# A change to a kernel

A Trainium2 kernel in raw Bass. Each change is traced through the code before it is run; then its result is given, and at the end why.

## The inputs

From the reference program:

~~~python
D_MODEL = 1024
BATCH = 1
SEQ = 1024
DEPTH = 1
MIX_WIDTH = D_MODEL // 2
HG_KEY_DIM = 128
HG_HEADS = MIX_WIDTH // HG_KEY_DIM
HG_VAL_DIM = MIX_WIDTH // HG_HEADS
HG_KEY_WIDTH = HG_HEADS * HG_KEY_DIM
HG_WIDTH = HG_HEADS * HG_VAL_DIM
HG_CHUNK = 64
DIFF_HEAD_DIM = 64
DIFF_HEADS = MIX_WIDTH // (2 * DIFF_HEAD_DIM)
DIFF_QK_WIDTH = DIFF_HEADS * 2 * DIFF_HEAD_DIM
DIFF_V_WIDTH = DIFF_HEADS * 2 * DIFF_HEAD_DIM
Q_BLOCK = 128
IN_WIDTH = 2 * HG_KEY_WIDTH + 2 * HG_WIDTH + 2 * DIFF_QK_WIDTH + 2 * DIFF_V_WIDTH + 2 * D_MODEL
RMS_EPS = 1e-6
kernel_name = "hybrid_hgrn2_diffattn_gated_block"
_drawn_inputs = setup_inputs
def setup_inputs(seed: int = 0) -> dict:
    key = jax.random.key(seed)
    ks = jax.random.split(key, 20)
    f32 = jnp.float32
    n = lambda k, shape, s: jax.random.normal(k, shape, f32) * s
    return {
        "x": n(ks[0], (BATCH, SEQ, D_MODEL), 1.0),
        "c": n(ks[1], (BATCH, D_MODEL), 1.0),
        "w_ada": n(ks[2], (DEPTH, D_MODEL, 3 * D_MODEL), D_MODEL ** -0.5),
        "b_ada": n(ks[3], (DEPTH, 3 * D_MODEL), 0.01),
        "g_pre": 1.0 + n(ks[4], (DEPTH, D_MODEL), 0.02),
        "g_post": 1.0 + n(ks[5], (DEPTH, D_MODEL), 0.02),
        "w_in": n(ks[6], (DEPTH, D_MODEL, IN_WIDTH), D_MODEL ** -0.5),
        "lb_logits": n(ks[7], (DEPTH + 1, HG_KEY_WIDTH), 0.5),
        "hg_norm_gain": 1.0 + n(ks[8], (DEPTH, HG_WIDTH), 0.02),
        "lambda_q1": n(ks[9], (DEPTH, DIFF_HEAD_DIM), 0.1),
        "lambda_k1": n(ks[10], (DEPTH, DIFF_HEAD_DIM), 0.1),
        "lambda_q2": n(ks[11], (DEPTH, DIFF_HEAD_DIM), 0.1),
        "lambda_k2": n(ks[12], (DEPTH, DIFF_HEAD_DIM), 0.1),
        "diff_norm_gain": 1.0 + n(ks[13], (DEPTH, DIFF_V_WIDTH), 0.02),
        "w_branch_a": n(ks[14], (DEPTH, HG_WIDTH, D_MODEL), HG_WIDTH ** -0.5),
        "w_branch_b": n(ks[15], (DEPTH, DIFF_V_WIDTH, D_MODEL), DIFF_V_WIDTH ** -0.5),
        "w_out": n(ks[16], (DEPTH, D_MODEL, D_MODEL), D_MODEL ** -0.5),
    }
def setup_inputs(seed=0):
    import zlib
    import numpy as np
    out = dict(_drawn_inputs(seed))
    spreads = {}
    factors = {'b_ada': 3.826,
     'g_pre': 3.243,
     'g_post': 13.595,
     'hg_norm_gain': 31.342,
     'lambda_q1': 27.691,
     'lambda_k1': 41.558,
     'lambda_k2': 37.352,
     'diff_norm_gain': 38.007,
     'lambda_q2': 8.0}
    for name, (base, spread) in spreads.items():
        noise = np.random.default_rng([zlib.crc32(name.encode()), seed]).standard_normal(out[name].shape)
        drawn = base * np.exp(spread * noise) if base else spread * noise
        out[name] = __import__('jax').numpy.asarray(drawn.astype(out[name].dtype))
    for name, factor in factors.items():
        out[name] = (out[name] * factor).astype(out[name].dtype)
    return out
~~~

## The kernel

This version passes the check below. Parts that the changes do not touch are left out, as marked.

~~~python
from contextlib import ExitStack
import numpy as np
import concourse.bass as bass
from concourse import mybir
ALU = mybir.AluOpType
ACT = mybir.ActivationFunctionType
AX_X = mybir.AxisListType.X
F32 = mybir.dt.float32
F32R = mybir.dt.float32r
I32 = mybir.dt.int32
P = 128
D = 1024
S = 1024
KT = D // P
NT = S // P
HALF = 512
HEADS = 4
MIX = 512
LEVELS = [1, 2, 4, 8, 16, 32, 64]
EPS = 1e-6
# ... lines 21 to 25 left out
RS = 2.0 ** -12
OVER = P / (RS * 2.0 ** 128)
RS_HALF = 2.0 ** -6
SCRATCH = 1024
BASE = {"q": 0, "f": 512, "i": 1024, "hg": 1536, "dq": 2048, "dk": 2560, "dv": 3072, "dg": 3584,
        "ma": 4096, "mb": 5120}
PAIRS = [("f", "q"), ("i", "hg"), ("dv", "dq"), ("dk", "dg")]
GROUPS = 4 * (HEADS + 2)
# ... lines 34 to 39 stand in the diff
def tile_of(g, j):
    r, pair = divmod(g, 4)
    if r < HEADS:
        return PAIRS[pair][j], r
    return ("ma" if r == HEADS else "mb"), 2 * pair + j
def at_product(r, kind_pair, x):
    return PROD * (4 * r + kind_pair) + x
def use(n):
    return n - 6
def slot(v):
    return v % 4 if v < 8 else (v - 8) % 3
def ring_at(v):
    return v - 3 if v < 11 else v - 2
def high_on_act(g):
    return g >= 2
def act_highs(v):
    return v - use(2 * PROD)
def pool_highs(v):
    return v
def act_reads(n):
    return sum((m % PROD) in COPIED for m in range(n + 1))
def dve_reads(n):
    return sum((m % PROD) in ADDED for m in range(2 * PROD, n + 1))
# ... lines 63 to 77 left out
CLIPA_AT, SQA_AT, OVERA_AT, ROOTA_AT, FINA_AT = (58, 59), (59, 60), (63, 70), (73, 73), (75, 76)
GATEA_AT, MULA_AT = (25, 28), (26, 29)
GATEA_0, MULA_0 = (30, 33), (31, 34)
# ... lines 81 to 87 stand in the diff
    for h in range(HEADS):
        s = m - ROUND_SLOTS * (h + 1)
        for name, at in (("dvt", DVT_AT), ("ssb", SSB_AT)):
            out += [(name, h, z) for z in range(2) if s == at[z]]
        for p, i in enumerate(ROWS):
# ... lines 93 to 96 left out
            out += [("tr", h, 2 * i + half) for half, at in enumerate(TR_AT[p]) if s == at]
    for h in range(HEADS):
# ... lines 99 to 116 left out
    return sum(x[0] in names for x in ORDER[:AT[u]])
def y_act(u):
    return before(u, [k for k, e in BANK_Y.items() if e == "act"])
def y_dve(u):
    return before(u, [k for k, e in BANK_Y.items() if e == "dve"])
# ... lines 122 to 129 left out
def build(nc, x, c, w_ada, b_ada, g_pre, g_post, w_in, lb_logits, hg_norm_gain, lambda_q1, lambda_k1,
          lambda_q2, lambda_k2, diff_norm_gain, w_branch_a, w_branch_b, w_out, out):
    ctx = ExitStack()
    with ctx:
        BLOCK = 4096
        START = SCRATCH + 128
        def block_at(name, at, n=1, dt=F32, shape=None):
            return nc.alloc_sbuf_tensor_at(name, shape or [P, int(n * 1024)], dt, offset=START + int(at * BLOCK))
        b_hi = [block_at(f"b_hi{m}", 4 * m, 2, F32R) for m in range(PROD)]
        b_lo = [block_at(f"b_lo{m}", 4 * m + 2, 2, F32R) for m in range(PROD)]
        b_raw = [block_at(f"b_raw{m}", 4 * m + 2, 2) for m in range(PROD)]
# ... lines 141 to 149 left out
        w_hi = [block_at(f"w_hi{n}", 32 + n, 0.5, F32R) for n in range(4)]
        w_lo = [block_at(f"w_lo{n}", 32.5 + n, 0.5, F32R) for n in range(4)]
        w_sum = [block_at(f"w_sum{n}", 32.5 + n, 0.5) for n in range(3)]
# ... lines 153 to 175 left out
        vec_rows = block_at("vec_rows", 52, 1, F32, [P, P])
        lam_in = block_at("lam_in", 52.5, 0.5, F32, [P, 4, 64])
        ada_g = [block_at(f"ada_g{n}", 47 + n) for n in range(4)]
# ... lines 179 to 202 stand in the diff
            small_at[0] += 4 * ((n + 7) // 8 * 8)
            return t
        ident = small("ident", P)
        causal = small("causal", P)
        ones = small("ones", P)
# ... lines 208 to 227 left out
        ss_o, r_o, t_o = col(NT), col(NT), col(1)
        assert used[0] <= 256
        o_dram = [nc.dram_tensor(f"o_kept{b}", [HEADS, P, S], F32).ap() for b in "ab"]
        pj = [ctx.enter_context(nc.psum_tensor(f"pj{n}", [P, HALF], F32)) for n in range(2)]
        sp = ctx.enter_context(nc.psum_tensor("sp", [P, 2, 1024], F32))
        bx = ctx.enter_context(nc.psum_tensor("bx", [P, HALF], F32))
        by = ctx.enter_context(nc.psum_tensor("by", [P, HALF], F32))
        def sem(name):
            return ctx.enter_context(nc.semaphore(name))
# ... lines 237 to 259 left out
        s_t1, s_t2, s_t3, s_t4 = sem("s_t1"), sem("s_t2"), sem("s_t3"), sem("s_t4")
        s_bhi = [sem(f"s_bhi{m}") for m in range(PROD)]
        s_blo = [sem(f"s_blo{m}") for m in range(PROD)]
        s_wq = [[sem(f"s_wq{z}_{m}") for m in range(4)] for z in range(2)]
        s_whi = sem("s_whi")
        s_whj = sem("s_whj")
        s_wsum = sem("s_wsum")
        s_wlo = sem("s_wlo")
        s_first = sem("s_first")
        s_proj = sem("s_proj")
        s_pja = sem("s_pja")
        s_pjd = sem("s_pjd")
# ... lines 272 to 276 left out
        s_unit = {n: sem("s_u_" + n) for n in ("ssa", "pv", "tr", "ssb", "vt", "lev", "kt", "dvt", "st", "o", "br", "qk")}
# ... lines 278 to 295 left out
        s_olo = [sem(f"s_olo{b}") for b in "ab"]
        s_wb = [sem(f"s_wb{z}") for z in range(2)]
        s_wbhi = sem("s_wbhi")
# ... lines 299 to 321 stand in the diff
        x_v = x[0]
        out_v = out[0]
        nc_ok = nc.allow_non_contiguous_dma(reason="columns of small vectors")
        ctx.enter_context(nc_ok)
        block = ctx.enter_context(nc.Block())
        mod_bank = sp[:, 1, HALF:2 * HALF]
        br_banks = [by, bx, sp[:, 1, 0:HALF], sp[:, 1, HALF:2 * HALF]]
        first_banks = [[by[:, :], bx[:, :]], [pj[0][:, :], pj[1][:, :]],
                       [sp[:, 0, 0:HALF], sp[:, 0, HALF:2 * HALF]], [sp[:, 1, 0:HALF], mod_bank]]
        XT_BANKS = [0, 1, 2, 3, 4, 5, 6, 0, 4, 5, 6, 4, 5, 6, 4, 5]
        xt_bank = [[first_banks[j][th] for th in range(2) for j in range(4)][n] for n in XT_BANKS]
        def part(t, n):
            return t[:, n * HALF:(n + 1) * HALF]
        def home(g, j, half):
            name, n = tile_of(g, j)
# ... lines 337 to 342 stand in the diff
                eng.wait_ge(s_unit["dvt"], 2 * HEADS)
            elif e == 5:
                eng.wait_ge(s_unit["ssa"], 2 * HEADS)
            elif e in (3, 7):
                eng.wait_ge(s_oah, 2 * HEADS)
        @block.sync
        def _(sp_):
            def load_w(g):
                for m in range(4):
                    j, kh = divmod(m, 2)
# ... lines 353 to 356 left out
            def load_wb(m):
# ... lines 358 to 360 left out
                src = (w_branch_a if b == 0 else w_branch_b)[0].rearrange("(k p) n -> p k n", p=P)
# ... lines 362 to 384 left out
            for g in range(2, GROUPS):
# ... lines 386 to 400 left out
                if pair == 1 and 2 <= r <= HEADS + 1:
                    sp_.wait_ge(s_obh, 2 * (r - 1))
                    sp_.dma_start(o_dram[1][r - 2], ob[:, :]).then_inc(s_kept[1], 16)
            for b in range(2):
                sp_.wait_ge(s_kept[b], 16 * HEADS)
            sp_.wait_ge(s_wlo, use(PROD * (GROUPS - 1)))
            load_wb(0)
            load_wb(1)
            sp_.wait_ge(s_proj, use(STEPS - PROD + M1) + 1)
            for h in range(HEADS):
                sp_.dma_start(o_raw[0][h][:, :], o_dram[0][h]).then_inc(s_or[0], 16)
# ... lines 412 to 439 stand in the diff
        N_CONST = 10 + 2 + 6 + 6
        @block.gpsimd
        def _(pool):
            def select(view, pattern, base, mult, fill, op=ALU.is_ge):
                pool.affine_select(out=view, in_=view, compare_op=op, fill=fill, base=base,
                                   pattern=pattern, channel_multiplier=mult).then_inc(s_const, 1)
                done[0] += 1
            done = [0]
            for t, v in [(ident, 0.0), (causal, 0.0), (ones, 1.0)] + [(m, 1.0) for m in masks] + [(sc, 0.0)]:
                pool.memset(t[:, :], v).then_inc(s_const, 1)
                done[0] += 1
# ... lines 451 to 458 left out
            sums = [0]
# ... lines 460 to 465 left out
            def ring_free(v):
                if v >= 4:
                    pool.wait_ge(s_proj, ring_at(v))
# ... lines 469 to 485 left out
            def weights(g, m):
# ... lines 487 to 496 left out
                elif m == M6:
                    s2 = w_sum[slot(v)]
# ... lines 499 to 512 left out
            for v in range(8):
                kh, j = divmod(v, 4)
                ring_free(v)
                pool.wait_ge(s_wq[j // 2][2 * (j % 2) + kh], 16)
                split(v, 0, w_raw[j // 2][2 * (j % 2) + kh])
            first_sum(2)
            for g in range(2, GROUPS):
                for m in range(PROD):
                    weights(g, m)
                if g + 1 < GROUPS:
                    first_sum(g + 1)
            def wb_low(m):
                z = m % 2
                if m < 2:
                    pool.wait_ge(s_kept[0], 16 * HEADS)
# ... lines 528 to 551 stand in the diff
                name, h, n = u
                if name in BANK_X:
                    if x_act(u):
# ... lines 555 to 560 left out
                if name == "qk":
# ... lines 562 to 567 left out
                    for c0 in range(0, w, HALF):
                        c1_ = min(c0 + HALF, w)
                        for m in range(2):
                            rows = slice(64 * m, 64 * m + 64)
                            last = pe.matmul(sp[:, m, c0:c1_], dq[rows, i * P:(i + 1) * P], dk[rows, c0:c1_],
# ... lines 573 to 576 left out
                if name == "tr":
                    i, half = divmod(n, 2)
                    pe.wait_ge(s_comb, row_no(h, i) + 1)
                    for kk in range(4 * half, min(i + 1, 4 * half + 4)):
                        last = pe.transpose(bx[:, (kk % 4) * P:(kk % 4 + 1) * P], p0[i % 2][:, kk * P:(kk + 1) * P],
                                            ident[:, :])
                elif name == "pv":
                    i = n
                    pe.wait_ge(s_xa, x_act(("tr", h, 2 * i + (i >= 4))) + 1)
                    for kk in range(i + 1):
                        last = pe.matmul(by[:, 0:P], va_tok[:, kk * P:(kk + 1) * P], at[:, kk * P:(kk + 1) * P],
# ... lines 588 to 699 left out
            for j in range(4):
                if j == 3:
                    pe.wait_ge(s_mod, len(PIECES))
                for kk in range(4):
                    if j == 0:
                        pe.wait_ge(s_bl, 4 + kk + 1)
                    last = first_product(j, 0, 1, kk)
                last.then_inc(s_proj, 1)
            for j, th in ((0, 0), (1, 0), (0, 1), (1, 1)):
                pe.wait_ge(s_wlo, 5 + j)
                for kk in range(4):
                    if j == 0:
                        pe.wait_ge(s_bl, 8 + 4 * th + kk + 1)
                    last = first_product(j, 1, th, kk)
                last.then_inc(s_proj if th else s_first, 1)
            for n in range(16):
# ... lines 716 to 721 left out
                last = first_product(j, 1, th, kk)
                if kk == 3:
                    last.then_inc(s_proj if th else s_first, 1)
            def product(n, half):
                g, m = divmod(n, PROD)
                v = use(n)
                if half == 0:
                    if n in (2 * PROD, 2 * PROD + 1):
                        pe.wait_ge(s_pja, 4)
                    elif (n - 2) % PROD in COPIED:
                        pe.wait_ge(s_pja, act_reads(n - 2))
                    else:
                        pe.wait_ge(s_pjd, dve_reads(n - 2))
# ... lines 735 to 740 stand in the diff
                    bank, wh, wl = pj[n % 2], w_hi[slot(v)][:, ks], w_lo[slot(v)][:, ks]
                    pe.matmul(bank[:, :], wh, part(b_hi[m], kk), start=(fresh and kk == 0), stop=False, skip_group_check=True)
                    pe.matmul(bank[:, :], wh, part(b_lo[m], kk), start=False, stop=False, skip_group_check=True)
                    last = pe.matmul(bank[:, :], wl, part(b_hi[m], kk), start=False, stop=(kk == 3), skip_group_check=True)
                if half == 1:
                    last.then_inc(s_proj, 1)
            for m in range(4 * PROD, SLOTS):
                if m == 53:
                    pe.wait_ge(s_agd, KT)
                    for e in range(KT):
                        last = pe.matmul(bx[:, e:e + 1], acc_g[:, e * P:(e + 1) * P], ones[:, 0:1], start=True, stop=True)
# ... lines 752 to 757 left out
            def branch(n):
                b, mh = divmod(n, 2 * KT)
                m, half = divmod(mh, 2)
                bank = br_banks[n % 4]
# ... lines 762 to 772 left out
                for h in range(HEADS):
                    pe.wait_ge(s_olo[b], h + 1)
                    hs = slice(h * P, (h + 1) * P)
                    os_ = slice(h * S + half * HALF, h * S + (half + 1) * HALF)
                    pe.matmul(bank[:, :], wb_hi[z][:, hs], o_hi[b][:, os_], start=(h == 0), stop=False)
                    pe.matmul(bank[:, :], wb_hi[z][:, hs], o_lo[b][:, os_], start=False, stop=False)
                    last = pe.matmul(bank[:, :], wb_lo[z][:, hs], o_hi[b][:, os_], start=False, stop=(h == HEADS - 1))
                last.then_inc(s_unit["br"], 1)
            for n in range(4 * KT):
                branch(n)
                if n == 16:
                    pe.wait_ge(s_pja, act_reads(STEPS - 1))
                    pe.wait_ge(s_pjd, dve_reads(STEPS - 1))
                    for e in range(KT):
# ... lines 787 to 818 stand in the diff
            for v in (c, b_ada, g_pre, g_post, hg_norm_gain, diff_norm_gain, lb_logits):
                rows = v.rearrange("a (k p) -> (a k) p", p=P)
                act.dma_start(vec_rows[row:row + rows.shape[0], :], rows).then_inc(s_small, 16)
                row += rows.shape[0]
            def square(t):
# ... lines 824 to 826 left out
                act.activation(sq_x[:, :], x_in[:, t * D:(t + 1) * D], ACT.Square,
                               accum_out=ss_x[:, t:t + 1]).then_inc(s_ssx, 1)
# ... lines 829 to 840 left out
            def affine(e):
                kh, th, kk = e // 8, e // 4 % 2, e % 4
# ... lines 843 to 846 left out
            def block_high(e):
                kh, th, kk = e // 8, e // 4 % 2, e % 4
# ... lines 849 to 898 left out
            def sum_high(m, raw):
                act.activation(b_hi[m][:, :], raw[:, :], ACT.Copy).then_inc(s_bhi[m], 1)
            def event(n):
                g, m = divmod(n, PROD)
                r = g // 4
                if m not in COPIED:
                    return
                act.wait_ge(s_proj, use(n) + 1)
                bank = pj[n % 2]
                if m == M1:
                    if g > 2:
                        act.wait_ge(s_pjd, dve_reads(n - PROD + M7 - M1))
                    act.activation(snap_a[:, :], bank[:, :], ACT.Copy).then_inc(s_pja, 1)
                elif m == M6:
                    if g > 2:
                        act.wait_ge(s_pjd, dve_reads(n - PROD + M3 - M6))
                    act.activation(snap_b[:, :], bank[:, :], ACT.Copy).then_inc(s_pja, 1)
# ... lines 916 to 921 stand in the diff
                    if name == "q":
                        act.wait_ge(s_unit["o"], 2 * r)
                    elif name == "hg" and r:
                        act.wait_ge(s_oah, 2 * r)
                    elif name == "dq" and r:
                        act.wait_ge(s_unit["qk"], 16 * r)
                    elif name == "dq":
                        act.wait_ge(s_bl, 16)
                    elif name == "dg" and r:
                        act.wait_ge(s_obh, 2 * r)
                    elif name == "dg":
                        act.wait_ge(s_t3, 1)
                    elif name == "ma":
                        y_free(act, e)
                    elif name == "mb":
                        act.wait_ge(s_obh, 2 * HEADS)
                    act.activation(dst, bank[:, :], ACT.Sigmoid if name == "mb" else ACT.Copy).then_inc(s_pja, 1)
# ... lines 939 to 944 left out
            def forget(r, half):
# ... lines 946 to 951 left out
                else:
                    bank = first_banks[0][half]
# ... lines 954 to 1053 left out
            for m in range(2 * PROD, SLOTS + 2):
# ... lines 1055 to 1106 left out
                if m in SUM_HIGH_AT:
# ... lines 1108 to 1112 left out
                    elif e == M7:
                        act.wait_ge(s_t3, 1)
                    else:
                        act.wait_ge(s_t4, 1)
                    sum_high(e, b_raw[e])
# ... lines 1118 to 1120 left out
                if m == 2 * (STEPS - PROD + M2 + 3):
                    o_high(0)
                if m == 2 * (STEPS - PROD + M7 + 2):
# ... lines 1124 to 1165 stand in the diff
            seq = [0]
            def then(ins):
                seq[0] += 1
                ins.then_inc(s_dv, 1)
                dve.wait_ge(s_dv, seq[0])
# ... lines 1171 to 1173 left out
            dve.tensor_tensor(lb_diff, lb_raw[:, 0:HEADS], lb_raw[:, HEADS:2 * HEADS], ALU.subtract).then_inc(s_lb, 1)
            dve.wait_ge(s_sigc, 1)
            then(dve.tensor_tensor(c_silu, c_col, c_sig, ALU.mult))
# ... lines 1177 to 1256 left out
            def sum_low(m, raw):
                dve.wait_ge(s_bhi[m], 1)
                dve.tensor_tensor(b_lo[m][:, :], raw[:, :], b_hi[m][:, :].bitcast(F32), ALU.subtract).then_inc(s_blo[m], 1)
# ... lines 1260 to 1262 left out
            def event(n):
                g, m = divmod(n, PROD)
                r = g // 4
                if m not in ADDED:
# ... lines 1267 to 1272 stand in the diff
                elif name == "q":
                    dve.wait_ge(s_unit["o"], 2 * r)
                elif name == "i" and r:
                    dve.wait_ge(s_unit["dvt"], 2 * r)
                elif name == "i":
                    dve.wait_ge(s_blo[M6], 1)
                elif name == "dv":
                    dve.wait_ge(s_unit["vt"], 2 * (r + 1))
                elif name == "dq" and r:
                    dve.wait_ge(s_unit["qk"], 16 * (r - 1) + 8)
                elif name == "dk" and r:
                    dve.wait_ge(s_unit["qk"], 16 * r)
                elif name in ("dq", "dk"):
                    dve.wait_ge(s_bl, 16)
                elif name == "hg" and r:
                    dve.wait_ge(s_oah, 2 * r)
                elif name == "dg" and r:
                    dve.wait_ge(s_obh, 2 * (r - 1) + 1)
                elif name == "dg":
                    dve.wait_ge(s_t3, 1)
                elif name == "ma":
                    y_free(dve, e)
                elif name == "mb":
                    dve.wait_ge(s_obh, 2 * HEADS)
                dve.wait_ge(s_proj, use(n) + 1)
                dve.wait_ge(s_pja, act_reads({M2: n - 1, M7: n - 1, M3: n - 3}[m]))
                dve.tensor_tensor(home(g, j, half), pj[n % 2][:, :], snap[:, :], ALU.add).then_inc(s_pjd, 1)
# ... lines 1300 to 1313 left out
            def unit(u):
# ... lines 1315 to 1323 left out
                elif name == "lev":
                    dve.wait_ge(s_unit["lev"], 8 * h + n + 1)
                    if n == 0:
                        if h:
                            dve.wait_ge(s_unit["o"], 2 * h)
                        for z in range(2):
# ... lines 1330 to 1333 left out
                            ins = dve.tensor_tensor(dst, src, eye.to_broadcast([64, NT, 64]), ALU.mult)
# ... lines 1335 to 1356 left out
                elif name == "st":
# ... lines 1358 to 1362 left out
                    for cc in range(4 * n, min(4 * n + 4, NT - 1)):
# ... lines 1364 to 1366 left out
                        else:
                            ins = dve.scalar_tensor_tensor(out=dst, in0=st[:, (cc - 1) * P:cc * P], scalar=f128_[:, cc:cc + 1],
# ... lines 1369 to 1404 left out
            for m in range(2 * PROD, SLOTS + 2):
# ... lines 1406 to 1451 left out
                if m == 61:
                    dve.wait_ge(s_lame, 1)
                    then(dve.tensor_tensor(neg_lam, lam_exp[:, 1:2], lam_exp[:, 0:1], ALU.subtract))
                    then(dve.tensor_scalar(neg_lam, neg_lam, -LAM_INIT, None, ALU.add))
                if m == 54:
                    dve.wait_ge(s_gps, 1)
                    then(dve.tensor_tensor(gate_col, bx[:, 0:KT], b_gate, ALU.add))
                    dve.tensor_tensor(gate_col, gate_col, post_col, ALU.mult).then_inc(s_gp, 1)
# ... lines 1460 to 1469 stand in the diff
                if n == 0:
                    dve.wait_ge(s_ms, 25)
                elif n == 2 * KT:
                    dve.wait_ge(s_ms, 28)
                    dve.wait_ge(s_pja, act_reads(STEPS - 1))
                dve.wait_ge(s_unit["br"], n + 1)
                bank = br_banks[n % 4]
                if b == 0:
                    dve.tensor_tensor(part(y[m], half), bank[:, :], part(y[m], half), ALU.mult).then_inc(s_bro, 1)
# ... lines 1479 to 1517 stand in the diff
    import concourse.bacc as bacc
    from concourse.bass_utils import run_bass_kernel_spmd
    nc = bacc.Bacc("TRN2", target_bir_lowering=False, num_devices=1, dynamic_dma_scratch_size=SCRATCH)
    arrays, args = {}, []
    for name in _INS:
        a = np.ascontiguousarray(inputs[name])
        arrays[f"in_{name}"] = a
        args.append(nc.dram_tensor(f"in_{name}", a.shape, mybir.dt.from_np(a.dtype), kind="ExternalInput").ap())
    out = nc.dram_tensor("out_x", inputs["x"].shape, F32, kind="ExternalOutput").ap()
# ... lines 1527 to 1529 left out
~~~

## The check

Each version is built for the chip and then run in the instruction-level simulator with its race detector on. The run must end, and the outputs must be finite and agree with the reference within bounds. A version can fail by a data race, a semaphore race, a deadlock, NaN or inf, wrong values, a read of memory that it has not written, or a refusal by the build. The simulator fills memory that was never written with NaN and refuses most reads of bytes that still belong to an earlier tile.

## Change 1, to the kernel above

~~~diff
--- before.py
+++ after.py
@@ -34,6 +34,8 @@
 PROD = 7
 STEPS = GROUPS * PROD
 ROUND = 4 * PROD
+PAIRS_OUT = NT // 2
+END = STEPS + PAIRS_OUT * PROD
 M1, M2, M6, M5, M7, M3, M4 = range(PROD)
 COPIED = (M1, M6, M5, M4)
 ADDED = (M2, M7, M3)
@@ -81,7 +83,6 @@
 SUM_HIGH_AT = {16: M6, 20: M5, 24: M7, 28: M4}
 SUM_LOW_AT = {17: M6, 21: M5, 26: M7, 30: M4}
 EVICT_AT = {19: (2, 0), 23: (2, 1), 27: (3, 0), 29: (3, 1)}
-Y_LOW_POOL = [0, 2, 4]
 PIECES = [(0, 2), (2, 4), (4, 8)]
 def units(m):
     out = []
@@ -179,24 +180,21 @@
         acc_g = block_at("acc_g", 53)
         Y_AT = [36, 38, 40, 41, 43, 37, 39, 42]
         y = [block_at(f"y{m}", Y_AT[m]) for m in range(KT)]
-        y_lo = [block_at(f"y_lo{m}", Y_AT[m], 1, F32R) for m in range(KT)]
-        sb = [block_at(f"sb{m}", 44 + m) for m in range(KT)]
-        y_hi = [block_at(f"y_hi{m}", 44 + m, 1, F32R) for m in range(KT)]
+        y_all = block_at("y_all", 44, 8)
+        sb = [y_all[:, m * S:(m + 1) * S] for m in range(KT)]
         o_raw = [[block_at(f"o_raw{b}{h}", (0, 12)[b] + h) for h in range(HEADS)] for b in range(2)]
         o_hi = [block_at(f"o_hi{b}", (4, 16)[b], 4, F32R) for b in range(2)]
         o_lo = [block_at(f"o_lo{b}", (8, 20)[b], 4, F32R) for b in range(2)]
         wb_raw = [block_at(f"wb_raw{z}", 28 + z / 2, 0.5) for z in range(2)]
         wb_hi = [block_at(f"wb_hi{z}", 29 + z / 2, 0.5, F32R) for z in range(2)]
         wb_lo = [block_at(f"wb_lo{z}", 52 + z / 2, 0.5, F32R) for z in range(2)]
-        WO_RAW = [24, 25, 26, 27, 12, 13, 14, 15]
-        WO_HI = [0, 1, 2, 3, 4, 5, 6, 7]
-        wo_raw = [block_at(f"wo_raw{m}", WO_RAW[m]) for m in range(KT)]
-        wo_lo = [block_at(f"wo_lo{m}", WO_RAW[m], 1, F32R) for m in range(KT)]
-        wo_hi = [block_at(f"wo_hi{m}", WO_HI[m], 1, F32R) for m in range(KT)]
-        gp_row = block_at("gp_row", 8)
-        res = [block_at(f"res{n}", 9 + n) for n in range(2)]
-        sq_o = block_at("sq_o", 11)
-        y2n = [block_at(f"y2n{n}", 20 + n) for n in range(2)]
+        wo_12 = block_at("wo_12", 24, 2)
+        wo_22 = block_at("wo_22", 30, 2)
+        y_sum = block_at("y_sum", 29, 0.5)
+        gp_row = block_at("gp_row", 53)
+        sq_o = block_at("sq_o", 28)
+        rows_o = [[block_at(f"rows_o{z}{j}", 36 + 2 * z + j) for j in range(2)] for z in range(2)]
+        res = [block_at(f"res{n}", 40 + n) for n in range(4)]
         small_at = [START + 54 * BLOCK + 2048]
         def small(name, n, dt=F32):
             t = nc.alloc_sbuf_tensor_at(name, [P, n], dt, offset=small_at[0])
@@ -299,23 +297,18 @@
         s_wblo = sem("s_wblo")
         s_bro = sem("s_bro")
         s_ysum = sem("s_ysum")
-        s_wo = [sem(f"s_wo{n}") for n in range(KT)]
-        s_wohi = sem("s_wohi")
-        s_wolo = sem("s_wolo")
-        s_yhi = sem("s_yhi")
-        s_ylo, s_ylop = sem("s_ylo"), sem("s_ylop")
+        s_wo = [sem(f"s_wo{n}") for n in range(4)]
         s_agl = [sem(f"s_agl{n}") for n in range(4)]
         s_agd = sem("s_agd")
         s_gpr = sem("s_gpr")
         s_gps = sem("s_gps")
         s_gp = sem("s_gp")
         s_gb = sem("s_gb")
-        s_y2 = sem("s_y2")
         s_y2s = sem("s_y2s")
         s_ro = sem("s_ro")
         s_rsqo = sem("s_rsqo")
         s_y2f = sem("s_y2f")
-        s_xr = [sem(f"s_xr{n}") for n in range(2)]
+        s_xr = [sem(f"s_xr{n}") for n in range(4)]
         s_fin, s_finp = sem("s_fin"), sem("s_finp")
         s_out = [sem(f"s_out{n}") for n in range(2)]
         w_in_v = w_in[0].rearrange("(k p) n -> p k n", p=P)
@@ -337,6 +330,11 @@
             buf = {"f": f, "q": q, "i": stage, "hg": gate_a, "dq": dq, "dk": dk, "dv": stage, "dg": gate_b,
                    "ma": y[n % KT], "mb": sb[n % KT]}[name]
             return part(buf, half)
+        def y_tile(j, kh, t):
+            v = y_all[:, :].rearrange("p (k n) -> p k n", k=KT)
+            return v[:, 4 * kh:4 * kh + 4, (t + 4 * j) * P:(t + 4 * j + 1) * P]
+        def in_four(t):
+            return t.rearrange("p (k n) -> p k n", k=4)
         def y_free(eng, e):
             eng.wait_ge(s_unit["o"], 2 * HEADS)
             if e == 4:
@@ -412,28 +410,39 @@
             sp_.wait_ge(s_proj, use(STEPS - PROD + M5) + 1)
             for h in range(HEADS):
                 sp_.dma_start(o_raw[1][h][:, :], o_dram[1][h]).then_inc(s_or[1], 16)
-            sp_.wait_ge(s_proj, use(STEPS - 1) + 1)
-            for kk in range(4):
-                sp_.dma_start(wo_raw[kk][:, :], w_out[0, kk * P:(kk + 1) * P, :]).then_inc(s_wo[kk], 16)
+            def load_wo(n, dst, kh, nh):
+                src = w_out[0, kh * HALF:(kh + 1) * HALF, nh * HALF:(nh + 1) * HALF].rearrange("(k p) n -> p k n", p=P)
+                sp_.dma_start(in_four(dst[:, :]), src).then_inc(s_wo[n], 16)
+            def load_res(i):
+                t, j = divmod(i, 2)
+                sp_.dma_start(res[i % 4][:, :], x_v[(t + 4 * j) * P:(t + 4 * j + 1) * P, :]).then_inc(s_xr[i % 4], 16)
+            sp_.wait_ge(s_olo[0], HEADS)
+            load_wo(0, b_raw[M1], 0, 0)
             for m in range(2, 2 * KT):
                 load_wb(m)
-                if m == 4:
-                    sp_.wait_ge(s_olo[1], HEADS)
-                if 4 <= m < 8:
-                    sp_.dma_start(wo_raw[m][:, :], w_out[0, m * P:(m + 1) * P, :]).then_inc(s_wo[m], 16)
-            for t in range(NT):
-                if t == 0:
+                if m == 2:
+                    sp_.wait_ge(s_proj, use(STEPS - 1) + 1)
+                    load_wo(1, wo_12, 0, 1)
+                if m == 3:
+                    sp_.wait_ge(s_wlo, use(STEPS - 1) + 1)
+                    load_wo(2, wo_22, 1, 1)
+                if m == 10:
                     sp_.wait_ge(s_unit["br"], 16)
-                if t >= 2:
-                    sp_.wait_ge(s_fin, t - 1)
-                sp_.dma_start(res[t % 2][:, :], x_v[t * P:(t + 1) * P, :]).then_inc(s_xr[t % 2], 16)
-                if t >= 1:
-                    sp_.wait_ge(s_fin, t)
-                    sp_.dma_start(out_v[(t - 1) * P:t * P, :], y2n[(t - 1) % 2][:, :]).then_inc(s_out[(t - 1) % 2], 16)
+                    load_wo(3, b_raw[M2], 1, 0)
+            sp_.wait_ge(s_ysum, 2 * KT)
+            for i in range(4):
+                load_res(i)
+            for i in range(NT - 1):
+                t, j = divmod(i, 2)
+                sp_.wait_ge(s_fin, i + 1)
+                sp_.dma_start(out_v[(t + 4 * j) * P:(t + 4 * j + 1) * P, :], rows_o[t % 2][j][:, :]).then_inc(s_out[t % 2], 16)
+                if i + 4 < NT:
+                    load_res(i + 4)
+            last = rows_o[1][1]
             sp_.wait_ge(s_fin, NT)
-            sp_.dma_start(out_v[(NT - 1) * P:NT * P, HALF:D], part(y2n[1], 1)).then_inc(s_out[1], 16)
+            sp_.dma_start(out_v[(NT - 1) * P:NT * P, HALF:D], part(last, 1)).then_inc(s_out[1], 16)
             sp_.wait_ge(s_finp, 1)
-            sp_.dma_start(out_v[(NT - 1) * P:NT * P, 0:HALF], part(y2n[1], 0)).then_inc(s_out[1], 16)
+            sp_.dma_start(out_v[(NT - 1) * P:NT * P, 0:HALF], part(last, 0)).then_inc(s_out[1], 16)
             sp_.wait_ge(s_out[0], 16 * NT // 2)
             sp_.wait_ge(s_out[1], 16 * NT // 2 + 16)
         N_IDENT = 10 + 1
@@ -528,24 +537,50 @@
                 pool.wait_ge(s_wbhi, m + 1)
                 pool.tensor_tensor(wb_lo[z][:, :], wb_raw[z][:, :], wb_hi[z][:, :].bitcast(F32),
                                    ALU.subtract).then_inc(s_wblo, 1)
-            def wo_low(kk):
-                pool.wait_ge(s_wohi, kk + 1)
-                pool.tensor_tensor(wo_lo[kk][:, :], wo_raw[kk][:, :], wo_hi[kk][:, :].bitcast(F32),
-                                   ALU.subtract).then_inc(s_wolo, 1)
-            def y_low(m):
-                pool.wait_ge(s_yhi, m + 1)
-                pool.tensor_tensor(y_lo[m][:, :], y[m][:, :], y_hi[m][:, :].bitcast(F32), ALU.subtract).then_inc(s_ylop, 1)
             for m in range(2 * KT):
                 wb_low(m)
-                if m - 10 in Y_LOW_POOL:
-                    y_low(m - 10)
-                if 3 <= m < 7:
-                    wo_low(m - 3)
-                if 10 <= m < 14:
-                    wo_low(m - 6)
+            def combine_y(dst, a, b, op):
+                pool.wait_ge(s_wsum, sums[0])
+                pool.tensor_tensor(dst, a, b, op).then_inc(s_wsum, 1)
+                sums[0] += 1
+                pool.wait_ge(s_wsum, sums[0])
+            def low_y(v, raw):
+                ring_free(v)
+                pool.wait_ge(s_whj, act_highs(v) + 1)
+                pool.tensor_tensor(in_four(w_lo[slot(v)][:, :]), raw, in_four(w_hi[slot(v)][:, :].bitcast(F32)),
+                                   ALU.subtract).then_inc(s_wlo, 1)
+            def first_sum_y(t):
+                pool.wait_ge(s_ysum, KT)
+                combine_y(y_tile(1, 0, t), y_tile(0, 0, t), y_tile(1, 0, t), ALU.subtract)
+            s2 = in_four(y_sum[:, :])
+            def second_sum_y(t):
+                pool.wait_ge(s_ysum, 2 * KT)
+                pool.wait_ge(s_unit["br"], 4 * KT)
+                combine_y(s2, y_tile(1, 1, t), y_tile(1, 0, t), ALU.subtract)
+            first_sum_y(0)
+            for t in range(PAIRS_OUT):
+                a11, a12, a21, a22 = [y_tile(j, kh, t) for j in range(2) for kh in range(2)]
+                v = use(STEPS + PROD * t)
+                low_y(v + M1, a11)
+                low_y(v + M2, a12)
+                if t == 0:
+                    second_sum_y(0)
+                pool.wait_ge(s_wlo, v + M6)
+                combine_y(a11, s2, a11, ALU.add)
+                low_y(v + M6, s2)
+                combine_y(a12, a12, a22, ALU.subtract)
+                low_y(v + M5, a11)
+                low_y(v + M7, a21)
+                combine_y(a12, a12, a21, ALU.add)
+                low_y(v + M3, a12)
+                low_y(v + M4, a22)
+                if t + 1 < PAIRS_OUT:
+                    first_sum_y(t + 1)
+                    second_sum_y(t + 1)
             pool.wait_ge(s_y2f, NT)
-            pool.wait_ge(s_xr[1], 16 * NT // 2)
-            pool.tensor_tensor(part(y2n[1], 0), part(y2n[1], 0), part(res[1], 0), ALU.add).then_inc(s_finp, 1)
+            pool.wait_ge(s_xr[3], 32)
+            last = rows_o[1][1]
+            pool.tensor_tensor(part(last, 0), part(last, 0), part(res[3], 0), ALU.add).then_inc(s_finp, 1)
         @block.tensor
         def _(pe):
             def unit(u):
@@ -735,6 +770,9 @@
                     pe.wait_ge(s_wlo, v + 1)
                     if g == 2 and m in (M6, M5, M7, M4):
                         pe.wait_ge(s_blo[m], 1)
+                    if g == GROUPS:
+                        pe.wait_ge(s_gpr, 1)
+                        pe.wait_ge(s_blo[m], 2 if m in (M6, M5, M7, M4) else 1)
                 fresh = m in (M1, M2, M5)
                 for kk in (2 * half, 2 * half + 1):
                     ks = slice(kk * P, (kk + 1) * P)
@@ -787,32 +825,9 @@
                         last = pe.matmul(pj[e // 4][:, (e % 4) * P:(e % 4 + 1) * P], gate_col[:, e:e + 1].to_broadcast([P, P]),
                                          ident[:, :], start=True, stop=True)
                     last.then_inc(s_gb, 1)
-            for t in range(NT - 1):
-                if t >= 2:
-                    pe.wait_ge(s_y2f, t - 1)
-                for kk in range(KT):
-                    if t == 0:
-                        if kk in Y_LOW_POOL:
-                            pe.wait_ge(s_ylop, Y_LOW_POOL.index(kk) + 1)
-                        else:
-                            pe.wait_ge(s_ylo, kk + 1 - sum(e < kk for e in Y_LOW_POOL))
-                        pe.wait_ge(s_wolo, kk + 1)
-                    yh, yl = (b[kk][:, t * P:(t + 1) * P] for b in (y_hi, y_lo))
-                    for lhs, rhs in ((yh, wo_hi), (yh, wo_lo), (yl, wo_hi)):
-                        for n in range(2):
-                            last = pe.matmul(sp[:, t % 2, n * HALF:(n + 1) * HALF], lhs, part(rhs[kk], n),
-                                             start=(kk == 0 and lhs is yh and rhs is wo_hi),
-                                             stop=(kk == KT - 1 and lhs is yl))
-                last.then_inc(s_y2, 1)
-            for n in range(2):
-                pe.wait_ge(s_y2f, NT - 2)
-                for kk in range(KT):
-                    yh, yl = (b[kk][:, (NT - 1) * P:NT * P] for b in (y_hi, y_lo))
-                    for lhs, rhs in ((yh, wo_hi), (yh, wo_lo), (yl, wo_hi)):
-                        last = pe.matmul(sp[:, 1, n * HALF:(n + 1) * HALF], lhs, part(rhs[kk], n),
-                                         start=(kk == 0 and lhs is yh and rhs is wo_hi),
-                                         stop=(kk == KT - 1 and lhs is yl))
-                last.then_inc(s_y2, 1)
+            for n in range(STEPS, END):
+                for half in range(2):
+                    product(n, half)
         @block.scalar
         def _(act):
             row = 0
@@ -916,6 +931,12 @@
                 elif m == M5:
                     act.wait_ge(s_pjd, dve_reads(n + M2 - M5))
                     act.activation(snap_a[:, :], bank[:, :], ACT.Copy).then_inc(s_pja, 1)
+                elif g >= GROUPS:
+                    t = g - GROUPS
+                    act.wait_ge(s_ysum, 2 * KT)
+                    if t >= 2:
+                        act.wait_ge(s_out[t % 2], 32 * (t // 2))
+                    act.activation(part(rows_o[t % 2][1], 0), bank[:, :], ACT.Copy).then_inc(s_pja, 1)
                 else:
                     name, e = tile_of(g, 1)
                     dst = home(g, 1, 0)
@@ -1124,42 +1145,78 @@
                     o_high(1)
                 if m in (SLOTS - 10, SLOTS - 8):
                     wb_high((m - SLOTS + 10) // 2)
-            def wo_high(kk):
-                act.wait_ge(s_wo[kk], 16)
-                if kk == 4:
-                    act.wait_ge(s_unit["br"], 16)
-                act.activation(wo_hi[kk][:, :], wo_raw[kk][:, :], ACT.Copy).then_inc(s_wohi, 1)
+            def y_high(n):
+                g, m = divmod(n, PROD)
+                t = g - GROUPS
+                v = use(n)
+                a11, a12, a21, a22 = [y_tile(j, kh, t) for j in range(2) for kh in range(2)]
+                act.wait_ge(s_proj, ring_at(v))
+                if m in (M1, M2, M4):
+                    act.wait_ge(s_ysum, {M1: KT - 1, M2: 2 * KT - 1, M4: 2 * KT}[m])
+                else:
+                    act.wait_ge(s_wsum, 5 * (g - 2) + {M6: 2, M5: 3, M7: 1, M3: 5}[m])
+                raw = {M1: a11, M2: a12, M6: in_four(y_sum[:, :]), M5: a11, M7: a21, M3: a12, M4: a22}[m]
+                act.activation(in_four(w_hi[slot(v)][:, :]), raw, ACT.Copy).then_inc(s_whj, 1)
             for n in range(4 * KT):
                 if n % 2 == 0 and 2 <= n < 4 * KT - 2:
                     wb_high(n // 2 + 1)
-                if n in (2, 4, 6, 8):
-                    if n == 2:
-                        act.wait_ge(s_olo[0], HEADS)
-                    wo_high(n // 2 - 1)
-                if n in (18, 20, 22, 24):
-                    wo_high(4 + (n - 18) // 2)
+                if n == 6:
+                    act.wait_ge(s_olo[0], HEADS)
+                    act.wait_ge(s_wo[0], 16)
+                    sum_high(M1, b_raw[M1])
+                if n == 10:
+                    act.wait_ge(s_olo[1], HEADS)
+                    act.wait_ge(s_t1, 5)
+                    sum_high(M5, b_raw[M5])
                 if n == 18:
+                    act.wait_ge(s_t2, 5)
+                    act.wait_ge(s_unit["br"], 16)
+                    sum_high(M6, b_raw[M4])
                     act.wait_ge(s_gb, 1)
                     act.activation(gp_row[:, 0:HALF], pj[0][:, :], ACT.Copy)
                     act.activation(gp_row[:, HALF:D], pj[1][:, :], ACT.Copy).then_inc(s_gpr, 1)
-                if n >= 16 and n % 2 == 1:
-                    m = (n - 16) // 2
-                    act.wait_ge(s_ysum, 2 * (m + 1))
-                    act.activation(y_hi[m][:, :], y[m][:, :], ACT.Copy).then_inc(s_yhi, 1)
-            def root_o(t):
-                act.wait_ge(s_ro, t + 1)
-                act.activation(r_o[:, t:t + 1], r_o[:, t:t + 1], ACT.Sqrt, scale=RS_HALF * RS_HALF).then_inc(s_rsqo, 1)
-            for t in range(NT - 1):
-                act.wait_ge(s_y2, t + 1)
-                if t:
-                    act.wait_ge(s_y2s, t)
-                act.activation(sq_o[:, :], sp[:, t % 2, :], ACT.Square, accum_out=ss_o[:, t:t + 1]).then_inc(s_y2s, 1)
-                root_o(t)
-            for n in range(2):
-                act.wait_ge(s_y2, NT + n)
-                act.wait_ge(s_y2s, NT - 1 + n)
-                act.activation(sq_o[:, 0:HALF], sp[:, 1, n * HALF:(n + 1) * HALF], ACT.Square,
-                               accum_out=(ss_o[:, NT - 1:NT], t_o)[n]).then_inc(s_y2s, 1)
+                if n == 20:
+                    act.wait_ge(s_wo[3], 16)
+                    sum_high(M2, b_raw[M2])
+                if n == 24:
+                    act.activation(t_o, ones[:, 0:1], ACT.Sqrt)
+                if n == 28:
+                    y_high(STEPS + M1)
+            def square_o(i, src, dst):
+                if i:
+                    act.wait_ge(s_y2s, i)
+                act.activation(sq_o[:, 0:src.shape[-1]], src, ACT.Square, accum_out=dst).then_inc(s_y2s, 1)
+            def root_o(i):
+                act.wait_ge(s_ro, i + 1)
+                act.activation(r_o[:, i:i + 1], r_o[:, i:i + 1], ACT.Sqrt, scale=RS_HALF * RS_HALF).then_inc(s_rsqo, 1)
+            y_high(STEPS + M2)
+            act.wait_ge(s_unit["br"], 4 * KT)
+            sum_high(M3, wo_22)
+            for n in range(STEPS, END):
+                t, x = divmod(n - STEPS, PROD)
+                if n > STEPS:
+                    event(n - 1)
+                if n + 2 < END:
+                    y_high(n + 2)
+                if t == 0 and x == 1:
+                    act.wait_ge(s_t3, 2)
+                    sum_high(M7, b_raw[M7])
+                if t == 0 and x == 2:
+                    sum_high(M4, b_raw[M4])
+                if t and x == 0:
+                    i = 2 * t - 1
+                    act.wait_ge(s_pja, act_reads(n - 1))
+                    square_o(i, rows_o[(t - 1) % 2][1][:, :], ss_o[:, i:i + 1])
+                if t and x == 1:
+                    root_o(2 * t - 1)
+                if x == PROD - 1:
+                    i = 2 * t
+                    act.wait_ge(s_pjd, dve_reads(n - 1))
+                    square_o(i, rows_o[t % 2][0][:, :], ss_o[:, i:i + 1])
+                    root_o(i)
+            square_o(NT - 1, part(rows_o[1][1], 1), ss_o[:, NT - 1:NT])
+            act.wait_ge(s_proj, use(END - 1) + 1)
+            square_o(NT, pj[(END - 1) % 2][:, :], t_o)
             root_o(NT - 1)
         @block.vector
         def _(dve):
@@ -1267,6 +1324,15 @@
                     return
                 j, half = {M2: (0, 0), M7: (1, 1), M3: (0, 1)}[m]
                 snap = snap_b if m == M3 else snap_a
+                if g >= GROUPS:
+                    t = g - GROUPS
+                    dve.wait_ge(s_ysum, 2 * KT)
+                    if t >= 2:
+                        dve.wait_ge(s_out[t % 2], 32 * (t // 2))
+                    dve.wait_ge(s_proj, use(n) + 1)
+                    dve.wait_ge(s_pja, act_reads({M2: n - 1, M7: n - 1, M3: n - 3}[m]))
+                    dve.tensor_tensor(part(rows_o[t % 2][j], half), pj[n % 2][:, :], snap[:, :], ALU.add).then_inc(s_pjd, 1)
+                    return
                 name, e = tile_of(g, j)
                 if name == "f":
                     dve.wait_ge(s_unit["st"], 2 * r)
@@ -1460,10 +1526,11 @@
                 if m == 2 * (STEPS - PROD + M6 + 3):
                     o_low(0)
             o_low(1)
-            def y_low(m):
-                dve.wait_ge(s_yhi, m + 1)
-                dve.tensor_tensor(y_lo[m][:, :], y[m][:, :], y_hi[m][:, :].bitcast(F32),
-                                  ALU.subtract).then_inc(s_ylo, 1)
+            def combine_w(m, a, b, done):
+                dve.tensor_tensor(b_raw[m][:, :], a[:, :], b[:, :], ALU.subtract).then_inc(done, 1)
+            def low_w(m, raw, done):
+                dve.wait_ge(s_bhi[m], done)
+                dve.tensor_tensor(b_lo[m][:, :], raw[:, :], b_hi[m][:, :].bitcast(F32), ALU.subtract).then_inc(s_blo[m], 1)
             for n in range(4 * KT):
                 b, mh = divmod(n, 2 * KT)
                 m, half = divmod(mh, 2)
@@ -1479,39 +1546,74 @@
                 else:
                     dve.tensor_tensor(part(sb[m], half), bank[:, :], part(sb[m], half), ALU.mult).then_inc(s_bro, 1)
                     dve.wait_ge(s_bro, n + 1)
-                    dve.tensor_tensor(part(y[m], half), part(y[m], half), part(sb[m], half), ALU.add).then_inc(s_ysum, 1)
-                    if half == 0 and m and m - 1 not in Y_LOW_POOL:
-                        y_low(m - 1)
-            y_low(KT - 1)
-            def norm_o(t):
-                if t == NT - 1:
+                    dve.tensor_tensor(part(sb[m], half), part(y[m], half), part(sb[m], half), ALU.add).then_inc(s_ysum, 1)
+                if n == 6:
+                    dve.wait_ge(s_olo[1], HEADS)
+                    dve.wait_ge(s_wo[0], 16)
+                    dve.wait_ge(s_wo[1], 16)
+                    combine_w(M5, wo_12, b_raw[M1], s_t1)
+                if n == 8:
+                    dve.wait_ge(s_t1, 5)
+                    dve.wait_ge(s_wo[2], 16)
+                    dve.wait_ge(s_proj, use(STEPS - 1) + 1)
+                    combine_w(M4, wo_22, b_raw[M5], s_t2)
+                if n == 10:
+                    dve.wait_ge(s_t2, 5)
+                    low_w(M1, b_raw[M1], 1)
+                if n == 12:
+                    low_w(M5, b_raw[M5], 2)
+                if n == 18:
+                    low_w(M6, b_raw[M4], 2)
+                if n == 20:
+                    dve.wait_ge(s_wo[3], 16)
+                    dve.wait_ge(s_blo[M6], 2)
+                    combine_w(M4, b_raw[M2], b_raw[M4], s_t4)
+                if n == 22:
+                    dve.wait_ge(s_t4, 2)
+                    low_w(M2, b_raw[M2], 1)
+            def norm_o(i):
+                t, j = divmod(i, 2)
+                if i == NT - 1:
                     dve.wait_ge(s_y2s, NT + 1)
-                    then(dve.tensor_tensor(ss_o[:, t:t + 1], ss_o[:, t:t + 1], t_o, ALU.add))
+                    then(dve.tensor_tensor(ss_o[:, i:i + 1], ss_o[:, i:i + 1], t_o, ALU.add))
                 else:
-                    dve.wait_ge(s_y2s, t + 1)
-                then(dve.tensor_scalar(ss_o[:, t:t + 1], ss_o[:, t:t + 1], RS / D, EPS * RS, ALU.mult, ALU.add))
-                dve.reciprocal(r_o[:, t:t + 1], ss_o[:, t:t + 1]).then_inc(s_ro, 1)
-                dve.wait_ge(s_rsqo, t + 1)
-            for t in range(NT - 1):
-                norm_o(t)
-                if t == 0:
+                    dve.wait_ge(s_y2s, i + 1)
+                then(dve.tensor_scalar(ss_o[:, i:i + 1], ss_o[:, i:i + 1], RS / D, EPS * RS, ALU.mult, ALU.add))
+                dve.reciprocal(r_o[:, i:i + 1], ss_o[:, i:i + 1]).then_inc(s_ro, 1)
+                dve.wait_ge(s_rsqo, i + 1)
+                if i == 0:
                     dve.wait_ge(s_gpr, 1)
-                if t >= 2:
-                    dve.wait_ge(s_out[t % 2], 16 * (t // 2))
-                dve.scalar_tensor_tensor(out=y2n[t % 2][:, :], in0=sp[:, t % 2, :], scalar=r_o[:, t:t + 1], in1=gp_row[:, :],
+            def finish_o(i):
+                t, j = divmod(i, 2)
+                o = rows_o[t % 2][j][:, :]
+                norm_o(i)
+                dve.scalar_tensor_tensor(out=o, in0=o, scalar=r_o[:, i:i + 1], in1=gp_row[:, :],
                                          op0=ALU.mult, op1=ALU.mult).then_inc(s_y2f, 1)
-                dve.wait_ge(s_y2f, t + 1)
-                dve.wait_ge(s_xr[t % 2], 16 * (t // 2 + 1))
-                dve.tensor_tensor(y2n[t % 2][:, :], y2n[t % 2][:, :], res[t % 2][:, :], ALU.add).then_inc(s_fin, 1)
+                dve.wait_ge(s_y2f, i + 1)
+                dve.wait_ge(s_xr[i % 4], 16 * (i // 4 + 1))
+                dve.tensor_tensor(o, o, res[i % 4][:, :], ALU.add).then_inc(s_fin, 1)
+            dve.wait_ge(s_unit["br"], 4 * KT)
+            combine_w(M7, wo_22, wo_12, s_t3)
+            low_w(M3, wo_22, 1)
+            for n in range(STEPS + 1, END):
+                t, x = divmod(n - STEPS, PROD)
+                event(n - 1)
+                if t == 0 and x == 2:
+                    dve.wait_ge(s_t3, 2)
+                    low_w(M7, b_raw[M7], 2)
+                    low_w(M4, b_raw[M4], 2)
+                if t and x == 1:
+                    finish_o(2 * t - 1)
+                if x == PROD - 1:
+                    finish_o(2 * t)
             norm_o(NT - 1)
-            dve.wait_ge(s_out[1], 16 * (NT // 2 - 1))
-            for n in range(2):
-                dve.scalar_tensor_tensor(out=part(y2n[1], n), in0=sp[:, 1, n * HALF:(n + 1) * HALF],
-                                         scalar=r_o[:, NT - 1:NT], in1=part(gp_row, n), op0=ALU.mult,
-                                         op1=ALU.mult).then_inc(s_y2f, 1)
+            last = rows_o[1][1]
+            for n, src in enumerate((pj[(END - 1) % 2][:, :], part(last, 1))):
+                dve.scalar_tensor_tensor(out=part(last, n), in0=src, scalar=r_o[:, NT - 1:NT], in1=part(gp_row, n),
+                                         op0=ALU.mult, op1=ALU.mult).then_inc(s_y2f, 1)
             dve.wait_ge(s_y2f, NT + 1)
-            dve.wait_ge(s_xr[1], 16 * NT // 2)
-            dve.tensor_tensor(part(y2n[1], 1), part(y2n[1], 1), part(res[1], 1), ALU.add).then_inc(s_fin, 1)
+            dve.wait_ge(s_xr[3], 32)
+            dve.tensor_tensor(part(last, 1), part(last, 1), part(res[3], 1), ALU.add).then_inc(s_fin, 1)
 _INS = ["x", "c", "w_ada", "b_ada", "g_pre", "g_post", "w_in", "lb_logits", "hg_norm_gain", "lambda_q1", "lambda_k1",
         "lambda_q2", "lambda_k2", "diff_norm_gain", "w_branch_a", "w_branch_b", "w_out"]
 def kernel(**inputs):
~~~

### Trace

1. Diff in order.
 - Constants `PAIRS_OUT`=4, `END`=168+28=196; `Y_LOW_POOL` removed.
 - Buffers: `y_all` (blocks 44-52, sliced as `sb`), `wo_12` 24-26, `wo_22` 30-32, `y_sum` 29, `gp_row` 53, `sq_o` 28, `rows_o` 36-40, `res` 40-44.
 - Semaphores: `s_wo` 4, `s_xr` 4; `s_wohi`, `s_wolo`, `s_yhi`, `s_ylo`, `s_ylop`, `s_y2` removed.
 - `y_tile`, `in_four`; new sync loads and stores.
 - Pool forms left-operand sums and lows in the `w_lo` ring.
 - PE runs `product(n, half)` for n=168..195 into `pj`.
 - ACT and DVE split W_out, evict, square, normalise.

2. Shapes. `y_all` has 8192 fp32, so `y_tile` is [P,4,128]; `in_four` of a 512-element ring slot is [P,4,128], and of a 2048-element block [P,4,512], matching `load_wo`'s source. Pool operands are all SBUF. `y_all` ends at 52, where `wb_lo` starts.

3. Algebra. Pool stores a21:=a11-a21 (S3), s2=a22-S3, a11:=s2+a11 (S1=a21+a22), a12:=a12-a22+S3, which is a12-s2. DVE stores T1=W12-W11, T2=W22-T1, T3=W22-W12, T4=W21-T2. Banks alternate: M1 bank 0, M2 bank 1, M6 adds onto M1, M5 is fresh on bank 1, M7 adds onto M6, M3 onto M5, M4 onto M7. C11=M2+snap_a, C22=U3+P5, C12=P5+P3+snap_b, and C21=U3+a22·T4, whose sign is right because T4 is W21-T2. `fresh` covers M1, M2, M5; by the Trainium skill's PSUM page each start clears the whole bank's bits, and the columns cover the bank. Values agree.

4. Do W_out pieces land on live bytes? Blocks: `b_hi[M1]` 0-2, `b_raw[M1]` 2-4, M2 4-8, M6 8-12, M5 12-16, M7 16-20, M3 20-24, M4 24-28. W11 goes to 2-4 (`o_raw[0]`) after `s_olo[0]`=4. W12 goes to 24-26, the old `b_hi[M4]`, after `s_proj` for STEPS-1. W22 goes to 30-32 after `s_wlo` 163-1=162, the last projection low. W21 goes to 6-8 (`o_hi[0]`) after br 16. The left-out buffer lines hide other names at 30-32, but the odd last group's raw weights would be finished by that wait.

5. Derived pieces. T1 to 14-16: `s_olo[1]` and both loads waited. T2 to 26-28: `s_t1` 5, `s_wo[2]`, `s_proj`. High of T2 goes to 8-10 (`o_lo[0]`), with ACT waiting br 16; its low to 10-12 waits `s_bhi[M6]` 2. T4 overwrites T2 after `s_blo[M6]` 2. Low of W11 overwrites 2-4 after `s_t2` 5, which follows the T1 read. Low of T1 at n=12 comes after the T2 read. T3 and the high of W22 enter 18-22, `o_hi[1]`/`o_lo[1]`, after br 32. High of T4 overwrites `wo_12`: could DVE still be reading it? `s_t3` 2 was waited at x=1 and follows the T3 read.

6. Does ACT read T4 unguarded, since no `s_t4` wait stands before `sum_high(M4, ...)`? DVE waited `s_t4` 2 at n=22 before issuing T3, and ACT waited `s_t3` 2. Closed transitively. The base counts 4 for `s_t1`, `s_t2` are on left-out lines; visible waits show `s_t3`, `s_t4` at 1.

7. Ring counts. n=168 gives v=162; PE needs `s_wlo` 163, and Pool's order M1, M2, M6, M5, M7, M3, M4 matches. slot(162)=1; `ring_at`=160 covers v=159, the previous user. `s_whj` target is 162-8+1=155, and ACT issues highs in order (n=28, then M2, then n+2). Last trip: n=193 issues 195, and `n + 2 < END` stops the rest.

8. Sums. ACT waits 5(g-2)+{M7 1, M6 2, M5 3, M3 5}. At g=24 the base is 110, i.e. five per group for 22 groups; the earlier sums are left out. Within a t the five `combine_y` calls have exactly those positions. M1 needs `s_ysum` 7: tiles 0-3, half 0, is the 7th; M2 needs the 15th; both right. First sum wants 8, both halves of tiles 0-3.

9. May a sum overwrite an operand still read? a11 and a12 change after `s_wlo` v+2, past both lows. `y_sum` for t+1 is written with `s_ysum`, `s_unit["br"]` and `s_wsum` waited: is the M6 low done? `low_y(v+M4)` waited `s_proj` ≥ v+4, so product M6 had finished, which needed that low. `y_sum` over `wb_hi[0]` waits br 32.

10. PE start. `pj` held the gate rows: `s_gpr` 1 closes it, after eviction waits on STEPS-2 and STEPS-1. `s_blo` targets are 2 for M6, M5, M7, M4 and 1 for M1, M2, M3, whose earlier blocks used `s_bl`. M7's low is issued at DVE x=2 and needs ACT x=1, which needs product M1, pool sum 3 and `s_t3` 2, whose T3 DVE issues before its loop. No cycle there.

11. Branch-loop blocking. DVE n=6 and 8 wait on sync loads at m=2 and 3, which depend on wb slots, not on DVE 6. Sync stalls at m=10 for br 16; branches 0-15 need wb up to 7, so they proceed. ACT n=20 calls `wb_high(11)` after sync passed m=10. Clear.

12. Evictions. ACT handles C21 and DVE the other three; t=2 waits `s_out[0]` 32, both t=0 stores. `rows_o` lies over y tiles at 36-40, and both engines wait `s_ysum` 16. `res` at 40-44 likewise. t=3 waits `s_out[1]` 32. `sq_o` at 28 is first written after ACT's br 32.

13. Norm order. Squares run i=0 (t0 x6), 1 (t1 x0), 2, ... 6 (t3 x6). Odd rows at x0 wait `s_pja`; their DVE half was covered by `s_pjd` at the previous x6. Could ACT and DVE block each other? At x6 DVE does M3's eviction before `finish_o`, and ACT's square wants only that; at x1 neither has an intervening need. PE's next M1 needs M3's eviction, already issued.

14. Tail. M4 at n=195 stays in `pj[1]`; ACT waits `s_proj` and squares it. `s_y2s` reaches 7+2=9, which DVE awaits. The warm-up write of `t_o` at n=24 has no increment, but the skill calls ACT strict FIFO, and later ACT completions (`s_y2s` 8) precede the second write. `s_y2f` 8 frees half 0 for Pool, 9 half 1. `s_xr[3]` reaches 32. `s_out[0]`=64, `s_out[1]`=48+32=80, as waited.

15. `gp_row` over `acc_g`: PE read `acc_g` at slot 53, before its `s_gb` increment, which ACT awaits.

16. Weighing. No fault found in printed lines. The riskiest new access is the in-place reuse of `y_sum` and `b_raw[M4]`; the former closes by `ring_free(v)` in `low_y`, the latter by `dve.wait_ge(s_blo[M6], 2)`. Residual risk lies in left-out base counts. A pass is forecast.

Verdict before the run: it passes the check (chance of passing: 85 in 100).

### Result

The version passed the check. It also gave the right result on a Trainium2 chip.

## Why change 1 passed

A near version read memory that it had not written, or went out of bounds:

~~~text
RuntimeError: Attempt to read data for sbuf tensor y_all_167 (id: 124) accessed memory that's potentially conflicting with
  - sb0_159 (line 138, 
~~~

From that version to this one (the hunks that bear on the fault; 9 others are left out):

~~~diff
--- before.py
+++ after.py
@@ -181,6 +181,6 @@
         Y_AT = [36, 38, 40, 41, 43, 37, 39, 42]
         y = [block_at(f"y{m}", Y_AT[m]) for m in range(KT)]
-        sb = [block_at(f"sb{m}", 44 + m) for m in range(KT)]
         y_all = block_at("y_all", 44, 8)
+        sb = [y_all[:, m * S:(m + 1) * S] for m in range(KT)]
         o_raw = [[block_at(f"o_raw{b}{h}", (0, 12)[b] + h) for h in range(HEADS)] for b in range(2)]
         o_hi = [block_at(f"o_hi{b}", (4, 16)[b], 4, F32R) for b in range(2)]
~~~

The change could most easily have broken on the 32 KiB at blocks 44 to 52. They are filled piecewise as `sb[m]`: by evictions through `home`, then by the branch multiply and add. They are then read across tiles through `y_tile`, a view of `y_all`.

What keeps this right is `sb = [y_all[:, m * S:(m + 1) * S] for m in range(KT)]`. From `home` to `y_tile`, every printed write and read of the `mb` gate and the branch sums in those bytes then uses one allocation; only earlier data there, such as `ada_g` at 47 to 51, has other names. Order comes from `s_ysum`: 8 before the first Pool sum, 7 and 15 before ACT's first two highs, 16 before Pool's second sum.

In the near version `sb` was eight separate `block_at` allocations beneath `y_all`. Its message names a read of `y_all_167` conflicting with `sb0_159`. The deciding rule comes from that message: in most reads, bytes last written under one tensor are refused when read through another overlapping one. The reading instruction is not named; likely it is an early `y_tile` read, either ACT's first `y_high` or Pool's first sum.

Addresses were identical in both versions, so the message shows a fault of ownership, not of placement. The near version on a chip: not run. The nine other hunks are not printed, and nothing in the message ties them to this fault.

The trace in hindsight. The forecast was right, but no step decided the real risk. Step 2 checks only the shape and extent of `y_all`, and step 8 only the counts. Step 1 notes that `y_all` is sliced as `sb`, but no step draws anything from it, so ownership of the bytes stayed unchecked. Step 16 names `y_sum` and `b_raw[M4]` as riskiest instead.

Step 3 is false as worded: "M1 bank 0, M2 bank 1" holds for t = 0 and 2. With `pj[n % 2]`, M1 at n = 175 and 189 uses bank 1; the pairing onto shared banks still holds.

Recounted and correct: 155 in step 7, 110 in step 8, 9, 64 and 80 in step 14.

Step 4 on raw weights, step 6 on bases of 4 and step 10 on `s_bl` rest on left-out lines; the pass settles them for the simulator.

To carry over. When a change reads several existing buffers through one new wide tensor at the same addresses, check that their writers use views of that tensor, because this simulator tracks who wrote the bytes by allocation as well as by address.
